# A change to a kernel

A Trainium2 kernel in raw Bass. Each change is traced through the code before it is run; then its result is given, and at the end why.

## The inputs

From the reference program:

~~~python
D_MODEL = 1024
BATCH = 1
SEQ = 256
DEPTH = 1
CONV_DIM = 512
CONV_WIDTH = 31
CONV_GROUPS = 8
N_HEADS = 8
HEAD_DIM = 64
ATTN_DIM = N_HEADS * HEAD_DIM
Q_BLOCK = 128
N_EXPERTS = 64
TOP_K = 8
N_GROUPS = 8
TOPK_GROUPS = 4
EXPERT_DIM = 256
SHARED_DIM = 256
ROUTED_SCALE = 2.5
TOKEN_CHUNK_MAX = 1024
EPS = 1e-6
OFF_CONV = 0
OFF_Q = OFF_CONV + 2 * CONV_DIM
OFF_K = OFF_Q + ATTN_DIM
OFF_V = OFF_K + ATTN_DIM
OFF_F = OFF_V + ATTN_DIM
OFF_GC = OFF_F + N_HEADS
OFF_GA = OFF_GC + D_MODEL
IN_COLS = OFF_GA + D_MODEL
kernel_name = "hybrid_conformer_fox_moe_block"
_drawn_inputs = setup_inputs
def setup_inputs(seed: int = 0) -> dict:
    key = jax.random.key(seed)
    ks = jax.random.split(key, 24)
    L, D = DEPTH, D_MODEL
    f32 = jnp.float32
    def nrm(k, shape, scale):
        return jax.random.normal(k, shape, f32) * scale
    return {
        "x": nrm(ks[0], (BATCH, SEQ, D), 1.0),
        "c": nrm(ks[1], (BATCH, D), 1.0),
        "w_ada": nrm(ks[2], (L, D, 6 * D), 0.1 * D ** -0.5),
        "b_ada": nrm(ks[3], (L, 6 * D), 0.02),
        "norm1_g": 1.0 + nrm(ks[4], (L, D), 0.02),
        "w_in": nrm(ks[5], (L, D, IN_COLS), D ** -0.5),
        "w_dw": nrm(ks[6], (L, CONV_WIDTH, CONV_DIM), CONV_WIDTH ** -0.5),
        "b_dw": nrm(ks[7], (L, CONV_DIM), 0.02),
        "conv_gn_g": 1.0 + nrm(ks[8], (L, CONV_DIM), 0.02),
        "conv_gn_b": nrm(ks[9], (L, CONV_DIM), 0.02),
        "w_conv_out": nrm(ks[10], (L, CONV_DIM, D), CONV_DIM ** -0.5),
        "q_norm_g": 1.0 + nrm(ks[11], (L, HEAD_DIM), 0.02),
        "k_norm_g": 1.0 + nrm(ks[12], (L, HEAD_DIM), 0.02),
        "b_forget": 2.0 + nrm(ks[13], (L, N_HEADS), 0.1),
        "w_attn_out": nrm(ks[14], (L, ATTN_DIM, D), ATTN_DIM ** -0.5),
        "w_out": nrm(ks[15], (L, D, D), D ** -0.5),
        "norm2_g": 1.0 + nrm(ks[16], (L, D), 0.02),
        "w_router": nrm(ks[17], (L, D, N_EXPERTS), D ** -0.5),
        "router_bias": nrm(ks[18], (L, N_EXPERTS), 0.01),
        "w_experts_gate_up": nrm(ks[19], (L, N_EXPERTS, D, 2 * EXPERT_DIM), D ** -0.5),
        "w_experts_down": nrm(ks[20], (L, N_EXPERTS, EXPERT_DIM, D), EXPERT_DIM ** -0.5),
        "w_shared_gate_up": nrm(ks[21], (L, D, 2 * SHARED_DIM), D ** -0.5),
        "w_shared_down": nrm(ks[22], (L, SHARED_DIM, D), SHARED_DIM ** -0.5),
    }
def setup_inputs(seed=0):
    import zlib
    import numpy as np
    out = dict(_drawn_inputs(seed))
    spreads = {}
    factors = {'b_ada': 3.036,
     'norm1_g': 8.0,
     'w_dw': 2.863,
     'b_dw': 8.0,
     'conv_gn_g': 8.0,
     'conv_gn_b': 8.0,
     'q_norm_g': 8.0,
     'k_norm_g': 8.0,
     'b_forget': 8.0,
     'w_attn_out': 3.801,
     'norm2_g': 8.0,
     'router_bias': 6.606}
    for name, (base, spread) in spreads.items():
        noise = np.random.default_rng([zlib.crc32(name.encode()), seed]).standard_normal(out[name].shape)
        drawn = base * np.exp(spread * noise) if base else spread * noise
        out[name] = __import__('jax').numpy.asarray(drawn.astype(out[name].dtype))
    for name, factor in factors.items():
        out[name] = (out[name] * factor).astype(out[name].dtype)
    return out
~~~

## The kernel

This version passes the check below. Parts that the changes do not touch are left out, as marked.

~~~python
import concourse.bass as bass
from concourse import mybir
from contextlib import ExitStack
def hybrid_conformer_fox_moe_block(
    nc, x, c, w_ada, b_ada, norm1_g, w_in, w_dw, b_dw, conv_gn_g, conv_gn_b, w_conv_out, q_norm_g,
    k_norm_g, b_forget, w_attn_out, w_out, norm2_g, w_router, router_bias, w_experts_gate_up,
    w_experts_down, w_shared_gate_up, w_shared_down, out,
):
    fp32, fp32r, i32, bf16 = mybir.dt.float32, mybir.dt.float32r, mybir.dt.int32, mybir.dt.bfloat16
    ALU = mybir.AluOpType
    ACT = mybir.ActivationFunctionType
    AX = mybir.AxisListType.X
    PART = 128
    SEQ, D = x.shape[1], x.shape[2]
    TH = SEQ // PART
    KD = D // PART
    TAPS, CONV = w_dw.shape[1], w_dw.shape[2]
    KC = CONV // PART
    HEADS, HD = b_forget.shape[1], q_norm_g.shape[1]
    E, F = w_experts_gate_up.shape[1], w_experts_down.shape[2]
    KF = F // PART
    ATT = HEADS * HD
    OFF_Q = 2 * CONV
    OFF_F = OFF_Q + 3 * ATT
    OFF_G = OFF_F + HEADS
    GROUPS, EPG, TOPG, TOPK = 8, 8, 4, 8
    ROUTED_SCALE = 2.5
    EPS = 1e-6
    W = 512
    SLOTS = SEQ * TOPK
    PADDED = SLOTS + PART
    NW = 4
    CAND = 2 * E
    T_START, T_EXP = 2, 2 + CAND
    GU, DN = KD * 2 * F, KF * D
    SLOTW = GU + DN
    NBUF = 5
    BUFW = KD * W
    NEG = -1.0e30
    LOWEST = -87.0
    WHOLE = 8388608.0
    ctx = ExitStack()
    with ctx:
        def sb(name, shape, dt=fp32):
            return ctx.enter_context(nc.sbuf_tensor(name, shape, dt))
        def sem(name):
            return ctx.enter_context(nc.semaphore(name))
        with nc.sbuf_tensor("ring", [PART, 4 * SLOTW], fp32) as ring:
            pass
        with nc.sbuf_tensor("first_weights", [PART, (NW - 1) * SLOTW], fp32) as first_weights:
            with nc.sbuf_tensor("split", [PART, SLOTW], fp32r) as split:
                pass
        raw = sb("raw", [PART, NW * SLOTW])
        with ExitStack() as early:
            def sbe(name, shape, dt=fp32):
                return early.enter_context(nc.sbuf_tensor(name, shape, dt))
# ... lines 57 to 74 left out
        hT = sb("hT", [PART, KD, PART])
        aT = sb("aT", [PART, KF, PART])
        early_rest = sb("early_rest", [PART, 9 * PART])
        work = sb("work", [PART, KD * PADDED])
        xs = sb("xs", [PART, TH, D])
        gate2 = sb("gate2", [PART, D])
        SI = sb("SI", [PART, TH, PART])
        ST = sb("ST", [PART, SEQ], fp32r)
        iota = sb("iota", [PART, PADDED])
# ... lines 84 to 90 left out
        def view(t, at, n, k=None):
            v = t[:, at:at + n]
            return v if k is None else v.rearrange("p (k n) -> p k n", k=k)
        TAIL = NBUF * BUFW
        IN_SPLIT = TAIL - (NW - 1) * SLOTW
# ... lines 96 to 119 left out
        AU = view(misc, 0, 1024, KC)
        BU = view(misc, 1024, 1024, KC)
# ... lines 122 to 130 left out
        probT = view(work, 13184, 768, 2)
        h2T = view(work, 10368, 2048, KD)
        sq2 = view(work, 0, 2 * D, TH)
        shT = hT[:, 0:4, :].rearrange("p (m k) n -> p m (k n)", m=2)
        shg = hT[:, 4:8, :].rearrange("p (m k) n -> p m (k n)", m=2)
        r = {n: work[:, 3072 + 128 * i:3200 + 128 * i].rearrange("p (t e) -> p t e", t=TH)
             for i, n in enumerate(("z", "s", "b", "e", "m", "rep", "sel"))}
# ... lines 138 to 162 left out
        SS = split[:, 0:IN_SPLIT].rearrange("p (b t s) -> p b t s", b=2, t=TH)
        hs = work[:, :].rearrange("p (k s) -> p k s", k=KD)
        act = sg
        bank = [ctx.enter_context(nc.psum_tensor(f"bank{i}", [PART, W], fp32)) for i in range(8)]
        acc = bank[4:8]
        psU, psY, psM = bank[0], bank[1:3], bank[3]
        def cols(w, n):
            return w[0, :, n:n + W].rearrange("(k p) n -> p k n", p=PART)
# ... lines 171 to 180 left out
        (AOUT, COUT, WOUT, SHGU, SHD) = (21, 22, 23, 25, 26)
        MOD = [order.index(("mod", j)) for j in range(4)]
        ADA2 = [order.index(("ada", j)) for j in range(8)]
        UNIT_PIECE = [order.index(("in", u // 2)) for u in range(18)]
        def used_by():
            done = {"mod": lambda j: (mod_rows, j + 1), "in": lambda j: (unit_done, 2 * j + 2),
                    "ada": lambda j: (adac_ready, j + 1)}
            users = [done[kind](j) for kind, j in order]
            return users + [(ya_done, 4), (yc_done, 4), (mo_done, 3), (mo_done, 4), (sgu_done, 2), (shared_done, 1)]
        def piece(n):
            k, m = pieces[n].shape[1:]
            return view(ring, (n % NBUF) * BUFW, k * m, k)
        def w_gu(b):
            return view(raw, b * SLOTW, GU, KD)
        def w_dn(b):
            return view(raw, b * SLOTW + GU, DN, KF)
# ... lines 197 to 203 left out
        cst, pool_chain, sel_ready, aug_zero, iota_ready, pad_ready = map(sem, (
            "cst", "pool_chain", "sel_ready", "aug_zero", "iota_ready", "pad_ready"))
# ... lines 206 to 226 left out
        h2_ready, h2T_ps, h2T_ready, logit_done, sgu_done, shg_ready, shT_ready = map(sem, (
            "h2_ready", "h2T_ps", "h2T_ready", "logit_done", "sgu_done", "shg_ready", "shT_ready"))
        cnt_done, left_ready, tcol_ready, tally_ps, tally_in, tally_ready = map(sem, (
            "cnt_done", "left_ready", "tcol_ready", "tally_ps", "tally_in", "tally_ready"))
# ... lines 231 to 233 left out
        E_ready, m1_done, SS_ready, gather_ps, gather_out_act, gather_out_dve, tabs_ready = map(sem, (
            "E_ready", "m1_done", "SS_ready", "gather_ps", "gather_out_act", "gather_out_dve", "tabs_ready"))
        big_gu, trio_gu, big_dn, trio_dn, h2r_hi, h2r_lo = map(sem, (
            "big_gu", "trio_gu", "big_dn", "trio_dn", "h2r_hi", "h2r_lo"))
        hT_ready, silu_done, act_ready, t_done, aT_ready, si_ready, sit_done, st_ready = map(sem, (
            "hT_ready", "silu_done", "act_ready", "t_done", "aT_ready", "si_ready", "sit_done", "st_ready"))
        y_hi, y_lo, shared_done, all_done, fin_gated, fin_dve, fin_pool = map(sem, (
            "y_hi", "y_lo", "shared_done", "all_done", "fin_gated", "fin_dve", "fin_pool"))
        BIG, MID, SMALL = 1, 2, (0, 3)
        TRIO_COLS = [(MID, 0), (MID, 32), (SMALL[0], 64), (SMALL[1], 96)]
        TRIO_WINDOWS = [(MID, 0, 64), (SMALL[0], 64, 32), (SMALL[1], 96, 32)]
        def trio_rank(s, g, n_big, n_trio):
            return n_big + g if s == MID else n_big + n_trio + 2 * g + SMALL.index(s)
        def loop_counts(engine):
            n_trio = engine.value_load(tab[0:1, 0:1], min_val=2, max_val=19)
            n_big = engine.value_load(tab[0:1, 1:2], min_val=3, max_val=E - 1)
            return n_trio, n_big
        def window_of(engine, j):
            return engine.value_load(tab[0:1, bass.ds(j + T_START, 1)], min_val=0, max_val=SLOTS)
        def expert_of(engine, j):
            return engine.value_load(tab[0:1, bass.ds(j + T_EXP, 1)], min_val=0, max_val=E - 1)
        MOD_B = [1, 2, 3, 4]
        H1T_B = [5, 6, 7, 0]
        UNIT_B = [1, 2, 3, 4]
        UNITS = ["g", "g", "a", "a", "q", "q", "k", "k", "v", "v"] + ["m"] * 8
        S_B, PT_B, O_B, M_B = [0, 1, 3, 5], 2, 4, [6, 7]
        MEAN_B = [6, 5]
# ... lines 261 to 263 left out
        def _(sp):
            sp.dma_start(crow, c[0].rearrange("(k p) -> k p", p=PART)).then_inc(c_in, 16)
            sp.dma_start(bada[0:PART:32, :, :], b_ada[0].rearrange("(q k n) -> q k n", q=4, k=3)).then_inc(bada_in, 16)
            sp.dma_start(xs[:, :, :], x[0].rearrange("(t p) d -> p t d", p=PART)).then_inc(x_in, 16)
            users = used_by()
            for n in range(len(pieces)):
                if n >= NBUF:
                    sp.wait_ge(*users[n - NBUF])
                    sp.wait_ge(piece_in[n % NBUF], 16 * (n // NBUF))
                sp.dma_start(piece(n), pieces[n]).then_inc(piece_in[n % NBUF], 16)
            def load_gu(b, e):
                sp.dma_start(w_gu(b), w_experts_gate_up[0, bass.ds(e, 1), :, :].rearrange(
                    "o (p k) n -> p (o k) n", p=PART)).then_inc(gu_in[b], 16)
            def load_dn(b, e):
                sp.dma_start(w_dn(b), w_experts_down[0, bass.ds(e, 1), :, :].rearrange(
                    "o (p k) n -> p (o k) n", p=PART)).then_inc(dn_in[b], 16)
            sp.wait_ge(*users[COUT])
            sp.wait_ge(*users[WOUT])
            sp.wait_ge(*users[WOUT + 1])
            sp.wait_ge(tabs_ready, 1)
            e = expert_of(sp, 0)
            load_gu(BIG, e)
            load_dn(BIG, e)
            sp.wait_ge(tally_ready, 1)
            n_trio, n_big = loop_counts(sp)
            for s in (MID,) + SMALL:
                e = expert_of(sp, trio_rank(s, 0, n_big, n_trio))
                if s == SMALL[0]:
                    sp.wait_ge(*users[SHGU])
                    sp.wait_ge(*users[SHD])
                if s == SMALL[1]:
                    sp.wait_ge(gather_ps, 4 * KD)
                load_gu(s, e)
                load_dn(s, e)
            def load_big(g):
                e = expert_of(sp, g)
                sp.wait_ge(big_gu, g)
                load_gu(BIG, e)
                sp.wait_ge(big_dn, g)
                load_dn(BIG, e)
            with sp.Fori(1, n_trio) as g:
                load_big(g)
                es = [expert_of(sp, trio_rank(s, g, n_big, n_trio)) for s in (MID,) + SMALL]
                sp.wait_ge(trio_gu, g)
                for s, e in zip((MID,) + SMALL, es):
                    load_gu(s, e)
                sp.wait_ge(trio_dn, g)
                for s, e in zip((MID,) + SMALL, es):
                    load_dn(s, e)
            with sp.Fori(n_trio, n_big) as g:
                load_big(g)
            for t in range(TH):
                for n in range(2):
                    sp.wait_ge((fin_pool, fin_dve)[t], n + 1)
                    sp.dma_start(out[0, t * PART:(t + 1) * PART, n * W:(n + 1) * W],
                                 xs[:, t, n * W:(n + 1) * W]).then_inc(out_done, 16)
            sp.wait_ge(out_done, 16 * TH * 2)
        @block.gpsimd
        def _(pool):
            chain = [0]
            def link(ins):
                chain[0] += 1
                ins.then_inc(pool_chain, 1)
                pool.wait_ge(pool_chain, chain[0])
# ... lines 328 to 378 left out
            pool.iota(iota[:, :], pattern=[[1, PADDED]], base=0, channel_multiplier=0,
                      allow_small_or_imprecise_dtypes=True).then_inc(iota_ready, 1)
            pool.wait_ge(iota_ready, 1)
            pool.wait_ge(left_ready, 1)
# ... lines 383 to 391 left out
            link(pool.tensor_scalar(na, na, many[:, 1:2], other, ALU.max, ALU.max))
            pool.tensor_scalar(tab[0:1, 1:2], nb, 1.0, na, ALU.add, ALU.max).then_inc(tally_ready, 1)
            pool.wait_ge(SS_ready, 8)
            pool.wait_ge(tabs_ready, 1)
            pool.memset(hs[:, :, SLOTS:PADDED], 0.0).then_inc(pad_ready, 1)
            for i in range(2):
                pool.wait_ge(fin_gated, i + 1)
                xo = xs[:, 0, i * W:(i + 1) * W]
                pool.tensor_tensor(xo, xo, iota[:, i * W:(i + 1) * W], ALU.add).then_inc(fin_pool, 1)
        @block.scalar
        def _(a):
            chain = [0]
            def link(ins):
                chain[0] += 1
                ins.then_inc(act_chain, 1)
                a.wait_ge(act_chain, chain[0])
# ... lines 408 to 413 left out
            for i, g in enumerate((q_norm_g, k_norm_g)):
                for half in range(2):
                    a.dma_start(qkrow[i:i + 1, half * HD:(half + 1) * HD], g).then_inc(row_in, 16)
            a.dma_start(bf[:, :], b_forget[0].rearrange("(h o) -> h o", o=1)).then_inc(bf_in, 16)
            with nc.allow_non_contiguous_dma(reason="eight columns of w_in"):
# ... lines 419 to 433 left out
            def ada_out(j):
                dst = (gate1, shift2, G2, gate2[:, :])[j // 2][:, (j % 2) * W:(j % 2) * W + W]
                a.wait_ge(ada_done, j + 1)
                a.activation(dst, bank[ADA2_B[j]][:, :], ACT.Identity if j // 2 == 2 else ACT.Copy,
                             bias=1.0 if j // 2 == 2 else 0.0).then_inc(ada2_out, 1)
            for u, kind in enumerate(UNITS[:10]):
# ... lines 440 to 456 left out
                if u == 7:
                    a.wait_ge(fpart_done, 1)
                    a.activation(fpart, bank[5][:, 0:SEQ], ACT.Copy).then_inc(fpart_out, 1)
                if u in (1, 4, 5, 6, 7, 8, 9):
                    ada_out({1: 0, 4: 2, 5: 3, 6: 4, 7: 5, 8: 6, 9: 7}[u])
# ... lines 462 to 471 left out
            def gate_out(h):
                a.wait_ge(unit_done, 10 + h + 1)
                a.activation(gates[:, 2 * h:2 * h + 2, :], bank[M_B[h % 2]][:, :].rearrange("p (k n) -> p k n", k=2),
                             ACT.Copy).then_inc(unit_out_act, 1)
            def head_exp(h):
                a.wait_ge(max_done, 2 * h + 2)
                if h >= 2:
                    a.wait_ge(pT_done, h - 1)
                ps, o = bank[S_B[h % 4]], 6 if h % 2 == 0 else 10
                a.activation(prob[:, h % 2, 0:PART], ps[:, 0:PART], ACT.Exp, bias=st2[:, o:o + 1],
                             accum_out=st2[:, o + 2:o + 3])
                a.activation(prob[:, h % 2, PART:3 * PART], ps[:, PART:3 * PART], ACT.Exp, bias=st2[:, o + 1:o + 2],
                             accum_out=st2[:, o + 3:o + 4]).then_inc(exp_done, 1)
# ... lines 485 to 507 left out
            def exp_z(t):
                a.wait_ge(z_ready, t + 1)
                a.activation(r["e"][:, t], r["z"][:, t], ACT.Exp, scale=-1.0).then_inc(ez_ready, 1)
            def h2_hi(t):
                a.wait_ge(h2_ready, 2 * t + 2)
                a.activation(h2r[0][:, t, :], h2[:, t, :], ACT.Copy).then_inc(h2r_hi, 1)
            for t in range(TH):
                a.wait_ge(x1_ready, 2 * t + 2)
# ... lines 516 to 523 left out
                for i in range(2):
                    a.wait_ge(h2T_ps, 2 * t + i + 1)
                    a.activation(h2T[:, 4 * i:4 * i + 4, t * PART:(t + 1) * PART],
                                 bank[4 + 2 * t + i][:, :].rearrange("p (k n) -> p k n", k=4), ACT.Copy).then_inc(h2T_ready, 1)
            h2_hi(1)
            exp_z(1)
            a.wait_ge(sgu_done, 1)
            a.activation(shg, bank[1][:, :].rearrange("p (k n) -> p k n", k=2), ACT.Silu).then_inc(shg_ready, 1)
            a.wait_ge(tally_ps, 1)
            a.activation(many, bank[6][0:1, 0:3], ACT.Copy).then_inc(tally_in, 1)
            a.wait_ge(tabs_ready, 1)
            a.wait_ge(tally_ready, 1)
            n_trio, n_big = loop_counts(a)
            for i in range(0, 4 * KD, 2):
                a.wait_ge(gather_ps, i + 1)
                a.activation(hs[:, i % KD, (i // KD) * W:(i // KD) * W + W], bank[0][:, :], ACT.Copy).then_inc(gather_out_act, 1)
            a.wait_ge(gather_out_dve, 2 * KD)
            a.wait_ge(gather_out_act, 2 * KD)
            a.wait_ge(pad_ready, 1)
            def big_input(g):
                p = window_of(a, g)
                a.activation(hT[:, :, :], hs[:, :, bass.ds(p, PART)], ACT.Copy).then_inc(hT_ready, 1)
            def trio_input(g):
                for s, c, n in TRIO_WINDOWS:
                    p = window_of(a, trio_rank(s, g, n_big, n_trio))
                    ins = a.activation(hT[:, :, c:c + n], hs[:, :, bass.ds(p, n)], ACT.Copy)
                ins.then_inc(hT_ready, 1)
            def gate():
                a.activation(sg[:, :].rearrange("s (k f) -> s f k", k=KF), psU[:, 0:F].rearrange("s (f k) -> s f k", k=KF),
                             ACT.Silu).then_inc(silu_done, 1)
            def turned(i):
                a.wait_ge(t_done, i + 1)
                a.activation(aT[:, :, :], psM[:, 0:F].rearrange("p (k n) -> p k n", k=KF), ACT.Copy).then_inc(aT_ready, 1)
            def outputs(i, down, count):
                a.wait_ge(down, count)
                a.wait_ge(st_ready, i + 2)
                for n in range(2):
                    a.activation(y2[:, 0, n * W:(n + 1) * W], psY[n][:, :], ACT.Copy, scale=wcol[:, 0:1]).then_inc(y_hi, 1)
            big_input(0)
            with a.Fori(0, n_trio) as g:
                a.wait_ge(big_gu, g + 1)
                gate()
# ... lines 566 to 580 left out
        def _(v):
            chain = [0]
            def link(ins):
                chain[0] += 1
                ins.then_inc(dve_chain, 1)
                v.wait_ge(dve_chain, chain[0])
            def rstd(t=0, n=TH):
                v.tensor_scalar(st2[:, 2 + t:2 + t + n], st2[:, t:t + n], 1.0 / D, EPS, ALU.mult, ALU.add).then_inc(sqrt_in, 1)
            def rstd2(done, t=0, n=TH):
                ms, root, r0, e, r1 = (st2[:, c + t:c + t + n] for c in (2, 4, 6, 8, 14))
                v.wait_ge(sqrt_out, done)
                link(v.reciprocal(r0, root))
                link(v.tensor_tensor(e, r0, r0, ALU.mult))
                link(v.tensor_tensor(e, e, ms, ALU.mult))
                link(v.tensor_scalar(e, e, -0.5, 1.5, ALU.mult, ALU.add))
                link(v.tensor_tensor(r1, r0, e, ALU.mult))
# ... lines 597 to 624 left out
            def mod_row_out(j):
                v.wait_ge(mod_rows, j + 1)
                v.tensor_copy(mod_row[:, j, :], bank[MOD_B[j]][:, :]).then_inc(mod_rows_out, 1)
            def mod_column(j):
                ks = slice(4 * (j // 2), 4 * (j // 2) + 4)
                b = bank[MOD_B[j]]
                v.wait_ge(mod_cols, j + 1)
                if j % 2 == 0:
                    link(v.tensor_tensor(modt[:, ks], b[:, 0:4], g1col[:, ks], ALU.mult))
                    v.tensor_tensor(G1[:, ks], modt[:, ks], b_scale[:, ks], ALU.add).then_inc(mod_ready, 1)
                else:
                    v.tensor_tensor(shift1[:, ks], b[:, 0:4], b_shift[:, ks], ALU.add).then_inc(mod_ready, 1)
            def h1_out(i):
                v.wait_ge(mod_ready, i + 1)
                v.wait_ge(h1T_ps, i + 1)
                for kk in range(2):
                    k = 2 * i + kk
                    v.tensor_scalar(h1T[:, k, :], bank[H1T_B[i]][:, kk * SEQ:(kk + 1) * SEQ], G1[:, k:k + 1],
                                    shift1[:, k:k + 1], ALU.mult, ALU.add).then_inc(h1T_dve, 1)
# ... lines 644 to 656 left out
            def gated(u):
                v.wait_ge(unit_done, u + 1)
                v.wait_ge(unit_out_act, u - 1)
                k = 2 * (u - 2)
                v.tensor_tensor(upad[:, k:k + 2, TAPS - 1:TAPS - 1 + SEQ],
                                bank[UNIT_B[u % 4]][:, :].rearrange("p (k n) -> p k n", k=2),
                                gsig[:, k:k + 2, :], ALU.mult).then_inc(unit_out_dve, 1)
# ... lines 664 to 672 left out
            def taps(n):
                first, last = taps_done[0], min(taps_done[0] + n, TAPS)
                taps_done[0] = last
                if first == last:
                    return
                with v.Fori(first, last) as j:
                    for k in range(KC):
                        v.wait_ge(conv_step, (j - 1) * KC + k + 1)
                        v.scalar_tensor_tensor(cacc[:, k, :], upad[:, k, bass.ds(j, SEQ)], convc[:, k, bass.ds(j, 1)],
                                               cacc[:, k, :], ALU.mult, ALU.add).then_inc(conv_step, 1)
# ... lines 683 to 711 left out
            def head_max(h):
                ps = bank[S_B[h % 4]]
                v.wait_ge(s_done, h + 1)
                o = 6 if h % 2 == 0 else 10
                v.tensor_reduce(st2[:, o:o + 1], ps[:, 0:PART], AX, ALU.max, negate=True).then_inc(max_done, 1)
                v.tensor_reduce(st2[:, o + 1:o + 2], ps[:, PART:3 * PART], AX, ALU.max, negate=True).then_inc(max_done, 1)
            def head_norm(h):
                o = 8 if h % 2 == 0 else 12
                v.wait_ge(exp_done, h + 1)
                link(v.reciprocal(st2[:, o:o + 2], st2[:, o:o + 2]))
                v.tensor_scalar(prob[:, h % 2, 0:PART], prob[:, h % 2, 0:PART], st2[:, o:o + 1], None, ALU.mult)
                v.tensor_scalar(prob[:, h % 2, PART:3 * PART], prob[:, h % 2, PART:3 * PART], st2[:, o + 1:o + 2],
                                None, ALU.mult).then_inc(p_ready, 1)
            def head_pT(h):
                v.wait_ge(pT_done, h + 1)
                if h >= 2:
                    v.wait_ge(o_done, h - 1)
                v.tensor_copy(probT[:, h % 2, :], bank[PT_B][:, 0:3 * PART]).then_inc(pT_out, 1)
            def head_out(h):
                if h % 2 == 1:
                    v.wait_ge(o_done, h + 1)
                    v.tensor_copy(oT[:, h // 2, :], bank[O_B][:, 0:SEQ]).then_inc(o_out, 1)
# ... lines 734 to 784 left out
            def h2_lo(t):
                v.wait_ge(h2r_hi, t + 1)
                v.wait_ge(h2T_ps, 2 * t + 2)
                v.tensor_tensor(h2r[1][:, t, :], h2[:, t, :], h2r[0][:, t, :].bitcast(fp32), ALU.subtract).then_inc(h2r_lo, 1)
            def clip(t):
                v.wait_ge(logit_done, t + 1)
                v.tensor_scalar(r["z"][:, t], bank[3 * t][:, 0:E], LOWEST, None, ALU.max).then_inc(z_ready, 1)
# ... lines 792 to 867 left out
            def emat(q):
                qs = slice(q * W, (q + 1) * W)
                link(v.tensor_scalar(Emat[:, qs], iota[0:E, qs], eend[:, 0:1], None, ALU.is_ge))
                v.scalar_tensor_tensor(Emat[:, qs], iota[0:E, qs], ecum[:, 0:1], Emat[:, qs].bitcast(fp32),
                                       ALU.is_ge, ALU.subtract).then_inc(E_ready, 1)
# ... lines 873 to 876 left out
            def select(q):
                for t in range(TH):
                    v.wait_ge(m1_done, 2 * q + t + 1)
                    if q >= 2:
                        v.wait_ge(gather_ps, KD * (q - 1))
                    v.tensor_tensor(SS[:, q % 2, t, :], bank[(6 if q == 0 else 2) + t][:, :], iota[:, q * W:(q + 1) * W],
                                    ALU.is_equal).then_inc(SS_ready, 1)
            select(0)
            v.wait_ge(shg_ready, 1)
            v.wait_ge(sgu_done, 2)
            v.tensor_tensor(shT, shg, bank[2][:, :].rearrange("p (k n) -> p k n", k=2), ALU.mult).then_inc(shT_ready, 1)
            for t in range(TH):
                v.tensor_scalar(wt[:, t, :], wt[:, t, :], st2[:, t:t + 1], ROUTED_SCALE, ALU.mult, ALU.mult)
            v.wait_ge(tally_ready, 1)
            for q in range(4):
                for i in range(KD * q + 1, KD * (q + 1), 2):
                    if i == KD * q + 3 and q < 3:
                        emat(q + 1)
                    if i == KD * q + 5 and q < 3:
                        select(q + 1)
                    v.wait_ge(gather_ps, i + 1)
                    v.tensor_copy(hs[:, i % KD, q * W:(q + 1) * W], bank[1][:, :]).then_inc(gather_out_dve, 1)
            n_trio, n_big = loop_counts(v)
            v.wait_ge(gather_ps, 4 * KD)
            v.tensor_scalar(ST[:, :], iota[:, 0:SEQ], 0.0, None, ALU.mult).then_inc(st_ready, 1)
            def select_tokens(p, e, c, n):
                for t in range(TH):
                    ins = v.tensor_scalar(SI[:, t, c:c + n], iota[:, bass.ds(p, n)], slotm[:, t, bass.ds(e, 1)],
                                          wt[:, t, bass.ds(e, 1)], ALU.is_equal, ALU.mult)
                return ins
            def big_si(g):
                select_tokens(window_of(v, g), expert_of(v, g), 0, PART).then_inc(si_ready, 1)
            def trio_si(g):
                for s, c, n in TRIO_WINDOWS:
                    j = trio_rank(s, g, n_big, n_trio)
                    ins = select_tokens(window_of(v, j), expert_of(v, j), c, n)
                ins.then_inc(si_ready, 1)
            def product(i):
                v.wait_ge(silu_done, i + 1)
                v.tensor_tensor(act[:, :].rearrange("s (k f) -> s k f", k=KF), sg[:, :].rearrange("s (k f) -> s k f", k=KF),
                                psU[:, F:2 * F].rearrange("s (f k) -> s k f", k=KF), ALU.mult).then_inc(act_ready, 1)
                v.wait_ge(sit_done, i + 1)
                v.tensor_scalar(ST[:, :], psU[:, 0:SEQ], 0.0, None, ALU.is_gt)
                v.reduce_sum(wcol[:, 0:1], psU[:, 0:SEQ], AX).then_inc(st_ready, 1)
            def outputs(i):
                for n in range(2):
                    v.wait_ge(y_hi, i * 2 + n + 1)
                    v.scalar_tensor_tensor(y2[:, 1, n * W:(n + 1) * W], psY[n][:, :], wcol[:, 0:1],
                                           y2[:, 0, n * W:(n + 1) * W].bitcast(fp32), ALU.mult, ALU.subtract).then_inc(y_lo, 1)
            v.tensor_scalar(y2[:, :, :], iota[:, 0:2 * D].rearrange("p (s d) -> p s d", s=2), 0.0, None,
                            ALU.mult).then_inc(y_lo, 2)
            big_si(0)
            with v.Fori(0, n_trio) as g:
# ... lines 930 to 937 left out
                big_si(g + 1)
                outputs(g + n_trio)
            for i in range(2 * TH):
                t, n = divmod(i, 2)
                v.wait_ge(all_done, i + 1)
                v.tensor_tensor(iota[:, i * W:(i + 1) * W], acc[i][:, :], gate2[:, n * W:(n + 1) * W], ALU.mult).then_inc(fin_gated, 1)
                if i >= 2:
                    v.wait_ge(fin_gated, i + 1)
                    xo = xs[:, t, n * W:(n + 1) * W]
                    v.tensor_tensor(xo, xo, iota[:, i * W:(i + 1) * W], ALU.add).then_inc(fin_dve, 1)
        @block.tensor
        def _(pe):
            mm, tr = nc.tensor.matmul, nc.tensor.transpose
            def arrived(n):
                pe.wait_ge(piece_in[n % NBUF], 16 * (n // NBUF + 1))
                return piece(n)
# ... lines 954 to 956 left out
            def ada(j):
                b = bank[ADA2_B[j - 4]]
                pe.wait_ge(adac_pool, j - 3)
                mm(b[:, :], ones[:, :], adac[:, j % 2, :], start=True, stop=True).then_inc(ada_done, 1)
            pe.wait_ge(row_in, 16 * 8)
            pe.wait_ge(vec_in, 32)
# ... lines 963 to 967 left out
            def mod_piece(j):
                w, b = arrived(MOD[j]), bank[MOD_B[j]]
                for k in range(KD):
                    ins = mm(b[32 * (k % 4):32 * (k % 4) + 32, :], sc_pad[:, k, :], w[:, k, :], start=(k < 4), stop=(k >= 4))
                ins.then_inc(mod_rows, 1)
            def mod_columns(j):
                pe.wait_ge(mod_rows_out, j + 1)
                for m in range(4):
                    ins = mm(bank[MOD_B[j]][:, m:m + 1], mod_row[:, j, m * PART:(m + 1) * PART], ones[:, 0:1], start=True, stop=True)
                ins.then_inc(mod_cols, 1)
# ... lines 978 to 996 left out
            def project_in(u, halves):
                w = piece(UNIT_PIECE[u])
                b = bank[UNIT_B[u % 4] if u < 10 else M_B[u % 2]]
                for kk in halves:
                    m = 2 * (u % 2) + kk
                    for k in range(KD):
                        ins = mm(b[:, kk * SEQ:(kk + 1) * SEQ], w[:, k, m * PART:(m + 1) * PART],
                                 h1T[:, k, :], start=(k == 0), stop=(k == KD - 1))
                if kk == 1:
                    ins.then_inc(unit_done, 1)
            def forget_and_stats():
                pe.wait_ge(sel_ready, 1)
                pe.wait_ge(fpart_out, 1)
                mm(bank[5][0:HEADS, 0:SEQ], fsel[:, :], fpart, start=True, stop=True).then_inc(f_done, 1)
                pe.wait_ge(unit_out_act, 6)
                for k in range(2 * KC):
                    q = 32 * (k % 4)
                    ins = mm(bank[6][q:q + 32, 0:SEQ], headsum[:, k, :], qksq[:, k, :], start=(k < 4), stop=(k >= 4))
                ins.then_inc(qkstat, 1)
# ... lines 1016 to 1070 left out
            def transposes(h):
                pe.wait_ge(p_ready, h + 1)
                if h >= 1:
                    pe.wait_ge(pT_out, h)
                for i in range(3):
                    o = i * PART
                    ins = tr(bank[PT_B][:, o:o + PART], prob[:, h % 2, o:o + PART], ident[:, :])
                ins.then_inc(pT_done, 1)
            def values(p):
                b = bank[O_B]
                pe.wait_ge(pT_out, 2 * p + 2)
                if p >= 1:
                    pe.wait_ge(o_out, p)
                for c, pc, t, first in ((0, 0, 0, True), (PART, PART, 0, True), (PART, SEQ, 1, False)):
                    for h in (2 * p, 2 * p + 1):
                        base = 64 * (h % 2)
                        ins = mm(b[base:base + HD, c:c + PART], v_sb[:, t, h * HD:(h + 1) * HD], probT[:, h % 2, pc:pc + PART],
                                 start=first, stop=(c == 0 or not first))
                ins.then_inc(o_done, 2)
# ... lines 1090 to 1096 left out
            def gate_half(i):
                u = 10 + i // 2
                if i % 2 == 0:
                    arrived(UNIT_PIECE[u])
                    if u >= 12:
                        pe.wait_ge(unit_out_act, 8 + u - 11)
                project_in(u, (i % 2,))
# ... lines 1104 to 1125 left out
            def project(w, src, i, done):
                for kk in range(2):
                    m = 2 * i + kk
                    for k in range(KC):
                        ins = mm(bank[3 + i][:, kk * SEQ:(kk + 1) * SEQ], w[:, k, m * PART:(m + 1) * PART],
                                 src[:, k, :], start=(k == 0), stop=(k == KC - 1))
                ins.then_inc(done, 1)
# ... lines 1133 to 1161 left out
            def h2_turned(t):
                for i in range(2):
                    pe.wait_ge(h2_ready, 2 * t + i + 1)
                    for kk in range(4):
                        k = 4 * i + kk
                        ins = tr(bank[4 + 2 * t + i][:, kk * PART:(kk + 1) * PART], h2[:, t, k * PART:(k + 1) * PART], ident[:, :])
                    ins.then_inc(h2T_ps, 1)
            def router_logits(t):
                for k in range(KD):
                    if k % 4 == 0:
                        pe.wait_ge(h2T_ready, 2 * t + k // 4 + 1)
                    ins = mm(bank[3 * t][:, 0:E], h2T[:, k, t * PART:(t + 1) * PART], router[:, k, :], start=(k == 0), stop=(k == KD - 1))
                ins.then_inc(logit_done, 1)
            def shared_up(t, m, ks=range(KD)):
                for k in ks:
                    ins = mm(bank[1 + m // 2][:, (m % 2) * SEQ + t * PART:(m % 2) * SEQ + (t + 1) * PART],
                             wsh[:, k, m * PART:(m + 1) * PART], h2T[:, k, t * PART:(t + 1) * PART], start=(k == 0), stop=(k == KD - 1))
                return ins
# ... lines 1180 to 1213 left out
            pe.wait_ge(tcol_ready, 3)
            mm(bank[6][0:1, 0:3], ones[:, 0:1], tcol, start=True, stop=True).then_inc(tally_ps, 1)
            shared_up(0, 3, range(0, 4))
            pe.wait_ge(tabs_ps_in, 1)
            mm(bank[7][0:1, 0:CAND], startv, perm, start=True, stop=True)
            mm(bank[7][0:1, CAND:2 * CAND], expc[:, :], perm, start=True, stop=True).then_inc(tabs_ps, 1)
            shared_up(0, 3, range(4, KD))
            pe.wait_ge(slotT_out, 1)
            for t in range(TH):
                ins = tr(bank[3][0:E, t * PART:(t + 1) * PART], slotm[:, t, :], ident[:, :])
            ins.then_inc(slotT_ps, 1)
            shared_up(1, 2)
            def shared_down():
                w = arrived(SHD)
                pe.wait_ge(shT_ready, 1)
                for t in range(TH):
                    for n in range(2):
                        for k in range(KF):
                            ins = mm(acc[2 * t + n][:, :], shT[:, k, t * PART:(t + 1) * PART], w[:, k, n * W:(n + 1) * W],
                                     start=(k == 0), stop=False)
                ins.then_inc(shared_done, 1)
            def select(q):
                pe.wait_ge(E_ready, q + 1)
                for t in range(TH):
                    if q >= 1:
                        pe.wait_ge(SS_ready, 2 * (q - 1) + t + 1)
                    mm(bank[(6 if q == 0 else 2) + t][:, :], slotT[:, t * PART:(t + 1) * PART], Emat[:, q * W:(q + 1) * W],
                       start=True, stop=True).then_inc(m1_done, 1)
            pe.wait_ge(tally_in, 1)
            pe.wait_ge(tabs_ready, 1)
            select(0)
            shared_up(1, 3).then_inc(sgu_done, 1)
            for q in range(4):
                pe.wait_ge(SS_ready, 2 * q + 2)
                if q == 0:
                    pe.wait_ge(h2r_lo, 2)
                if q == 1:
                    shared_down()
                for k in range(KD):
                    i = q * KD + k
                    if k == KD // 2 and q < 3:
# ... lines 1255 to 1257 left out
                    if i >= 2:
                        pe.wait_ge((gather_out_act, gather_out_dve)[i % 2], i // 2)
                    for s in range(2):
                        for t in range(TH):
                            ins = mm(bank[i % 2][:, :], h2r[s][:, t, k * PART:(k + 1) * PART], SS[:, q % 2, t, :],
                                     start=(s == t == 0), stop=(s == 1 and t == TH - 1))
                    ins.then_inc(gather_ps, 1)
            pe.wait_ge(gather_out_act, 2 * KD)
            pe.wait_ge(gather_out_dve, 2 * KD)
            PASSES = [(t, n, s) for t in range(TH) for n in range(2) for s in range(2)]
            def scatter(passes, stop=False):
                for t, n, s in passes:
                    ins = mm(acc[2 * t + n][:, :], ST[:, t * PART:(t + 1) * PART], y2[:, s, n * W:(n + 1) * W],
                             start=False, stop=(stop and s == 1))
                return ins
            def both(i):
                pe.wait_ge(y_lo, i * 2 + 2)
                scatter(PASSES[:5])
                pe.wait_ge(act_ready, i + 1)
                for k in range(KF):
                    ins = tr(psM[:, k * PART:(k + 1) * PART], act[:, k * PART:(k + 1) * PART], ident[:, :])
                ins.then_inc(t_done, 1)
                scatter(PASSES[5:])
                pe.wait_ge(si_ready, i + 1)
                for t in range(TH):
                    ins = tr(psU[:, t * PART:(t + 1) * PART], SI[:, t, :], ident[:, :])
                ins.then_inc(sit_done, 1)
                pe.wait_ge(aT_ready, i + 1)
            def big(i, g):
                wg, wd = w_gu(BIG), w_dn(BIG)
                pe.wait_ge(hT_ready, i + 1)
                pe.wait_ge(st_ready, i + 1)
                pe.wait_ge(gu_in[BIG], g * 16 + 16)
                for k in range(KD):
                    ins = mm(psU[:, :], hT[:, k, :], wg[:, k, :], start=(k == 0), stop=(k == KD - 1))
                ins.then_inc(big_gu, 1)
                both(i)
                pe.wait_ge(dn_in[BIG], g * 16 + 16)
                for n in range(2):
                    for k in range(KF):
                        ins = mm(psY[n][:, :], aT[:, k, :], wd[:, k, n * W:(n + 1) * W], start=(k == 0), stop=(k == KF - 1))
                ins.then_inc(big_dn, 1)
            def trio(i, g):
                pe.wait_ge(hT_ready, i + 1)
                pe.wait_ge(st_ready, i + 1)
                for s in (MID,) + SMALL:
                    pe.wait_ge(gu_in[s], g * 16 + 16)
                for k in range(KD):
                    for s, c in TRIO_COLS:
                        ins = mm(psU[c:c + 32, :], hT[:, k, c:c + 32], w_gu(s)[:, k, :], start=(k == 0), stop=(k == KD - 1))
                ins.then_inc(trio_gu, 1)
                both(i)
                for s in (MID,) + SMALL:
                    pe.wait_ge(dn_in[s], g * 16 + 16)
                for n in range(2):
                    for k in range(KF):
                        for s, c in TRIO_COLS:
                            ins = mm(psY[n][c:c + 32, :], aT[:, k, c:c + 32], w_dn(s)[:, k, n * W:(n + 1) * W],
                                     start=(k == 0), stop=(k == KF - 1))
                ins.then_inc(trio_dn, 1)
            pe.wait_ge(tally_ready, 1)
            n_trio, n_big = loop_counts(pe)
            with pe.Fori(0, n_trio) as g:
                big(g * 2, g)
                trio(g * 2 + 1, g)
            with pe.Fori(n_trio, n_big) as g:
                big(g + n_trio, g)
            pe.wait_ge(st_ready, n_big + n_trio + 1)
            pe.wait_ge(y_lo, n_big * 2 + n_trio * 2 + 2)
            for i in range(2 * TH):
                scatter(PASSES[2 * i:2 * i + 2], stop=True).then_inc(all_done, 1)
_INS = ["x", "c", "w_ada", "b_ada", "norm1_g", "w_in", "w_dw", "b_dw", "conv_gn_g", "conv_gn_b", "w_conv_out",
        "q_norm_g", "k_norm_g", "b_forget", "w_attn_out", "w_out", "norm2_g", "w_router", "router_bias",
        "w_experts_gate_up", "w_experts_down", "w_shared_gate_up", "w_shared_down"]
def kernel(**inputs):
# ... lines 1333 to 1338 left out
    for name in _INS:
        a = _np.ascontiguousarray(inputs[name])
        arrays[f"in_{name}_dram"] = a
        args.append(nc.dram_tensor(f"in_{name}_dram", a.shape, _mybir.dt.from_np(a.dtype), kind="ExternalInput").ap())
    out = nc.dram_tensor("out_dram", inputs["x"].shape, _mybir.dt.float32, kind="ExternalOutput").ap()
# ... lines 1344 to 1346 left out
~~~

## The check

Each version is built for the chip and then run in the instruction-level simulator with its race detector on. The run must end, and the outputs must be finite and agree with the reference within bounds. A version can fail by a data race, a semaphore race, a deadlock, NaN or inf, wrong values, a read of memory that it has not written, or a refusal by the build. The simulator fills memory that was never written with NaN and refuses most reads of bytes that still belong to an earlier tile. The race detector takes semaphore waits and drains, with what follows from them, as order. Queue order serves between TensorE's matmuls and transposes, except in the row-tile case below; on another engine it does not order a compute instruction's write after an earlier compute instruction's read, whatever the distance. It also counts as data races, when nothing orders them, two engines on one PSUM bank and 32-partition quadrant, reads included; two matmuls from different row tiles of one tiling mode into one bank and quadrant; and two Pool instructions in which different Q7 cores both read or both write the same 16 partitions, the cores being counted from each operand's start partition. A wait on an engine's compute instruction covers its earlier compute instructions. Most reads of SBUF or PSUM bytes last written under another tensor's name are refused, padding included.

## Change 1, to the kernel above

~~~diff
--- before.py
+++ after.py
@@ -235,6 +235,7 @@
             "E_ready", "m1_done", "SS_ready", "gather_ps", "gather_out_act", "gather_out_dve", "tabs_ready"))
         big_gu, trio_gu, big_dn, trio_dn, h2r_hi, h2r_lo = map(sem, (
             "big_gu", "trio_gu", "big_dn", "trio_dn", "h2r_hi", "h2r_lo"))
+        hT_half = sem("hT_half")
         hT_ready, silu_done, act_ready, t_done, aT_ready, si_ready, sit_done, st_ready = map(sem, (
             "hT_ready", "silu_done", "act_ready", "t_done", "aT_ready", "si_ready", "sit_done", "st_ready"))
         y_hi, y_lo, shared_done, all_done, fin_gated, fin_dve, fin_pool = map(sem, (
@@ -286,20 +287,21 @@
             load_dn(BIG, e)
             sp.wait_ge(tally_ready, 1)
             n_trio, n_big = loop_counts(sp)
-            for s in (MID,) + SMALL:
-                e = expert_of(sp, trio_rank(s, 0, n_big, n_trio))
-                if s == SMALL[0]:
-                    sp.wait_ge(*users[SHGU])
-                    sp.wait_ge(*users[SHD])
-                if s == SMALL[1]:
-                    sp.wait_ge(gather_ps, 4 * KD)
-                load_gu(s, e)
-                load_dn(s, e)
+            es = [expert_of(sp, trio_rank(s, 0, n_big, n_trio)) for s in (MID,) + SMALL]
+            load_gu(MID, es[0])
+            load_dn(MID, es[0])
+            sp.wait_ge(*users[SHGU])
+            load_gu(SMALL[0], es[1])
+            sp.wait_ge(gather_ps, 4 * KD)
+            load_gu(SMALL[1], es[2])
+            sp.wait_ge(*users[SHD])
+            load_dn(SMALL[0], es[1])
+            load_dn(SMALL[1], es[2])
             def load_big(g):
                 e = expert_of(sp, g)
                 sp.wait_ge(big_gu, g)
                 load_gu(BIG, e)
-                sp.wait_ge(big_dn, g)
+                sp.wait_ge(big_dn, g * 2)
                 load_dn(BIG, e)
             with sp.Fori(1, n_trio) as g:
                 load_big(g)
@@ -307,13 +309,13 @@
                 sp.wait_ge(trio_gu, g)
                 for s, e in zip((MID,) + SMALL, es):
                     load_gu(s, e)
-                sp.wait_ge(trio_dn, g)
+                sp.wait_ge(trio_dn, g * 2)
                 for s, e in zip((MID,) + SMALL, es):
                     load_dn(s, e)
             with sp.Fori(n_trio, n_big) as g:
                 load_big(g)
-            for t in range(TH):
-                for n in range(2):
+            for n in range(2):
+                for t in range(TH):
                     sp.wait_ge((fin_pool, fin_dve)[t], n + 1)
                     sp.dma_start(out[0, t * PART:(t + 1) * PART, n * W:(n + 1) * W],
                                  xs[:, t, n * W:(n + 1) * W]).then_inc(out_done, 16)
@@ -395,9 +397,9 @@
             pool.wait_ge(tabs_ready, 1)
             pool.memset(hs[:, :, SLOTS:PADDED], 0.0).then_inc(pad_ready, 1)
             for i in range(2):
-                pool.wait_ge(fin_gated, i + 1)
+                pool.wait_ge(fin_gated, 2 * i + 1)
                 xo = xs[:, 0, i * W:(i + 1) * W]
-                pool.tensor_tensor(xo, xo, iota[:, i * W:(i + 1) * W], ALU.add).then_inc(fin_pool, 1)
+                pool.tensor_tensor(xo, xo, iota[:, 2 * i * W:(2 * i + 1) * W], ALU.add).then_inc(fin_pool, 1)
         @block.scalar
         def _(a):
             chain = [0]
@@ -534,15 +536,25 @@
             a.wait_ge(tabs_ready, 1)
             a.wait_ge(tally_ready, 1)
             n_trio, n_big = loop_counts(a)
+            def big_half(p, half, done):
+                ks = slice(half * (KD // 2), (half + 1) * (KD // 2))
+                a.activation(hT[:, ks, :], hs[:, ks, bass.ds(p, PART)], ACT.Copy).then_inc(done, 1)
+            def big_input(g):
+                p = window_of(a, g)
+                big_half(p, 0, hT_half)
+                big_half(p, 1, hT_ready)
+            p0 = window_of(a, 0)
             for i in range(0, 4 * KD, 2):
+                if i == 4 * KD - 2:
+                    a.wait_ge(pad_ready, 1)
+                    a.wait_ge(gather_out_dve, 2 * KD - 2)
+                    a.wait_ge(gather_out_act, 2 * KD - 1)
+                    big_half(p0, 0, hT_half)
                 a.wait_ge(gather_ps, i + 1)
                 a.activation(hs[:, i % KD, (i // KD) * W:(i // KD) * W + W], bank[0][:, :], ACT.Copy).then_inc(gather_out_act, 1)
             a.wait_ge(gather_out_dve, 2 * KD)
             a.wait_ge(gather_out_act, 2 * KD)
-            a.wait_ge(pad_ready, 1)
-            def big_input(g):
-                p = window_of(a, g)
-                a.activation(hT[:, :, :], hs[:, :, bass.ds(p, PART)], ACT.Copy).then_inc(hT_ready, 1)
+            big_half(p0, 1, hT_ready)
             def trio_input(g):
                 for s, c, n in TRIO_WINDOWS:
                     p = window_of(a, trio_rank(s, g, n_big, n_trio))
@@ -555,11 +567,10 @@
                 a.wait_ge(t_done, i + 1)
                 a.activation(aT[:, :, :], psM[:, 0:F].rearrange("p (k n) -> p k n", k=KF), ACT.Copy).then_inc(aT_ready, 1)
             def outputs(i, down, count):
-                a.wait_ge(down, count)
                 a.wait_ge(st_ready, i + 2)
                 for n in range(2):
+                    a.wait_ge(down, count * 2 + n - 1)
                     a.activation(y2[:, 0, n * W:(n + 1) * W], psY[n][:, :], ACT.Copy, scale=wcol[:, 0:1]).then_inc(y_hi, 1)
-            big_input(0)
             with a.Fori(0, n_trio) as g:
                 a.wait_ge(big_gu, g + 1)
                 gate()
@@ -938,10 +949,10 @@
                 big_si(g + 1)
                 outputs(g + n_trio)
             for i in range(2 * TH):
-                t, n = divmod(i, 2)
+                n, t = divmod(i, 2)
                 v.wait_ge(all_done, i + 1)
-                v.tensor_tensor(iota[:, i * W:(i + 1) * W], acc[i][:, :], gate2[:, n * W:(n + 1) * W], ALU.mult).then_inc(fin_gated, 1)
-                if i >= 2:
+                v.tensor_tensor(iota[:, i * W:(i + 1) * W], acc[2 * t + n][:, :], gate2[:, n * W:(n + 1) * W], ALU.mult).then_inc(fin_gated, 1)
+                if t == 1:
                     v.wait_ge(fin_gated, i + 1)
                     xo = xs[:, t, n * W:(n + 1) * W]
                     v.tensor_tensor(xo, xo, iota[:, i * W:(i + 1) * W], ALU.add).then_inc(fin_dve, 1)
@@ -1223,15 +1234,14 @@
                 ins = tr(bank[3][0:E, t * PART:(t + 1) * PART], slotm[:, t, :], ident[:, :])
             ins.then_inc(slotT_ps, 1)
             shared_up(1, 2)
-            def shared_down():
+            def shared_down(outs):
                 w = arrived(SHD)
                 pe.wait_ge(shT_ready, 1)
-                for t in range(TH):
-                    for n in range(2):
-                        for k in range(KF):
-                            ins = mm(acc[2 * t + n][:, :], shT[:, k, t * PART:(t + 1) * PART], w[:, k, n * W:(n + 1) * W],
-                                     start=(k == 0), stop=False)
-                ins.then_inc(shared_done, 1)
+                for t, n in outs:
+                    for k in range(KF):
+                        ins = mm(acc[2 * t + n][:, :], shT[:, k, t * PART:(t + 1) * PART], w[:, k, n * W:(n + 1) * W],
+                                 start=(k == 0), stop=False)
+                return ins
             def select(q):
                 pe.wait_ge(E_ready, q + 1)
                 for t in range(TH):
@@ -1248,7 +1258,9 @@
                 if q == 0:
                     pe.wait_ge(h2r_lo, 2)
                 if q == 1:
-                    shared_down()
+                    shared_down(((0, 0), (0, 1), (1, 0)))
+                    pe.wait_ge(tally_ready, 1)
+                    n_trio, n_big = loop_counts(pe)
                 for k in range(KD):
                     i = q * KD + k
                     if k == KD // 2 and q < 3:
@@ -1262,8 +1274,7 @@
                             ins = mm(bank[i % 2][:, :], h2r[s][:, t, k * PART:(k + 1) * PART], SS[:, q % 2, t, :],
                                      start=(s == t == 0), stop=(s == 1 and t == TH - 1))
                     ins.then_inc(gather_ps, 1)
-            pe.wait_ge(gather_out_act, 2 * KD)
-            pe.wait_ge(gather_out_dve, 2 * KD)
+            shared_down(((1, 1),)).then_inc(shared_done, 1)
             PASSES = [(t, n, s) for t in range(TH) for n in range(2) for s in range(2)]
             def scatter(passes, stop=False):
                 for t, n, s in passes:
@@ -1285,10 +1296,12 @@
                 pe.wait_ge(aT_ready, i + 1)
             def big(i, g):
                 wg, wd = w_gu(BIG), w_dn(BIG)
-                pe.wait_ge(hT_ready, i + 1)
+                pe.wait_ge(hT_half, g + 1)
                 pe.wait_ge(st_ready, i + 1)
                 pe.wait_ge(gu_in[BIG], g * 16 + 16)
                 for k in range(KD):
+                    if k == KD // 2:
+                        pe.wait_ge(hT_ready, i + 1)
                     ins = mm(psU[:, :], hT[:, k, :], wg[:, k, :], start=(k == 0), stop=(k == KD - 1))
                 ins.then_inc(big_gu, 1)
                 both(i)
@@ -1296,7 +1309,7 @@
                 for n in range(2):
                     for k in range(KF):
                         ins = mm(psY[n][:, :], aT[:, k, :], wd[:, k, n * W:(n + 1) * W], start=(k == 0), stop=(k == KF - 1))
-                ins.then_inc(big_dn, 1)
+                    ins.then_inc(big_dn, 1)
             def trio(i, g):
                 pe.wait_ge(hT_ready, i + 1)
                 pe.wait_ge(st_ready, i + 1)
@@ -1314,18 +1327,17 @@
                         for s, c in TRIO_COLS:
                             ins = mm(psY[n][c:c + 32, :], aT[:, k, c:c + 32], w_dn(s)[:, k, n * W:(n + 1) * W],
                                      start=(k == 0), stop=(k == KF - 1))
-                ins.then_inc(trio_dn, 1)
-            pe.wait_ge(tally_ready, 1)
-            n_trio, n_big = loop_counts(pe)
+                    ins.then_inc(trio_dn, 1)
             with pe.Fori(0, n_trio) as g:
                 big(g * 2, g)
                 trio(g * 2 + 1, g)
             with pe.Fori(n_trio, n_big) as g:
                 big(g + n_trio, g)
             pe.wait_ge(st_ready, n_big + n_trio + 1)
-            pe.wait_ge(y_lo, n_big * 2 + n_trio * 2 + 2)
-            for i in range(2 * TH):
-                scatter(PASSES[2 * i:2 * i + 2], stop=True).then_inc(all_done, 1)
+            for n in range(2):
+                pe.wait_ge(y_lo, n_big * 2 + n_trio * 2 + n + 1)
+                for t in range(TH):
+                    scatter([(t, n, 0), (t, n, 1)], stop=True).then_inc(all_done, 1)
 _INS = ["x", "c", "w_ada", "b_ada", "norm1_g", "w_in", "w_dw", "b_dw", "conv_gn_g", "conv_gn_b", "w_conv_out",
         "q_norm_g", "k_norm_g", "b_forget", "w_attn_out", "w_out", "norm2_g", "w_router", "router_bias",
         "w_experts_gate_up", "w_experts_down", "w_shared_gate_up", "w_shared_down"]
~~~

### Trace

1. The hunks in order:
   - New semaphore `hT_half`.
   - SP start loads: the SHGU, `gather_ps` and SHD waits now guard `load_gu(0)`, `load_gu(3)` and the two `load_dn` apart; `big_dn` and `trio_dn` are waited at `g * 2`.
   - Output stores run n outer, t inner.
   - Pool end: `fin_gated` at `2 * i + 1`, iota slot `2 * i`.
   - ACT: `big_input` is split into halves over k of `hT`. The first half of window 0 moves into the gather loop at i = 30; the `pad_ready` wait moves with it.
   - ACT `outputs`: one wait per n, `count * 2 + n - 1`.
   - DVE end: `n, t = divmod(i, 2)`, bank `acc[2 * t + n]`.
   - PE: `shared_down` is cut into three outputs at q = 1 and (1, 1) after the gather; `loop_counts` moves to q = 1; the two gather_out waits go; `big` waits `hT_half`, then `hT_ready` at k = 4; `big_dn`/`trio_dn` rise per n; the closing scatter is n outer.

2. SP loads. SLOTW = 4096 + 2048 = 6144 and BUFW = 4096. SHGU is piece 25, ring slot 0, columns 0 to 4096, which is the gate-up part of raw slot 0. SHD is piece 26, ring slot 1, 2 * 1024 columns at 4096 to 6144, the down part of slot 0. `load_gu(SMALL[0])` follows `users[SHGU]` and `load_dn(SMALL[0])` follows `users[SHD]`, so each overwrite is behind its last reader. Slot 3 begins at column 18432, where `SS` lies; its load follows `gather_ps` 32. These hold.

3. Can the later `shared_done` hang SP? It rises after i = 31 on PE and needs `shT_ready` and piece 26, both independent of these loads. `tally_ready` at q = 1 comes from Pool after `left_ready` and `tally_in`; the Pool lines in between are partly left out, but the printed Pool waits on `SS_ready` stand after `tally_ready`. No cycle shows.

4. Down counts. Each pass now gives two increments. ACT with count g+1 waits 2g+1 for n = 0 and 2g+2 for n = 1. SP waits `g * 2` before reloading, which is all of g passes. While PE writes `psY[1]` (bank 2), ACT and DVE may read `psY[0]` (bank 1): different banks, so no collision. The loop bodies in ACT (lines 566 to 580) are left out.

5. Closing order. i = 0..3 gives (n, t) = (0,0), (0,1), (1,0), (1,1). PE scatters in that order into `acc[2t+n]`, and DVE reads the same bank. Pool i = 0 waits 1 and reads iota slot 0; i = 1 waits 3 and reads slot 2, both t = 0. DVE takes t = 1, slots 1 and 3. With T passes, `y_lo` is 2 + 2T at the end, so 2T + 1 covers half 0 of the last pass and 2T + 2 half 1. SP stores wait `fin_pool`/`fin_dve` at n + 1. Consistent.

6. First half of window 0 on ACT. It reads `hs[:, 0:4, p..p+128]`; the last writes to k = 0..3 are i = 24..27. `gather_out_dve` 14 covers odd i up to 27 and `gather_out_act` 15 covers even i up to 28. `pad_ready` covers the tail columns. The reads are closed.

7. What bytes does that half write, and who still reads them? The destination is `hT[:, 0:4, :]`. The view `shT = hT[:, 0:4, :].rearrange(...)` is the same bytes under the same tensor name; `shg` is `hT[:, 4:8]`. PE reads `shT[:, k, t * PART:(t + 1) * PART]` in `shared_down`. For t = 1, k = 0 that is `hT[:, 1]`, and for k = 1 it is `hT[:, 3]`.

8. When does PE read it? Three outputs run at q = 1, before i = 8. PE signals `gather_ps` after each gather, and ACT's evacuation 28 waits on 29, so those reads precede ACT's write. The fourth, `shared_down(((1, 1),))`, is issued after the i = 31 gather. ACT's write needs only `gather_out_act` 15 (i = 28 evacuated), `gather_out_dve` 14 and `pad_ready`. It waits on neither `shared_done` nor `gather_ps` 31. So nothing orders PE's read of `hT[:, 1]` and `hT[:, 3]` before ACT's overwrite.

9. Does something order them the other way? PE's `hT_half` wait is inside `big`, after this read. PE at i = 30 waits `gather_out_act` 15, which ACT raises before `big_half`. So neither order exists: a write and a read of the same SBUF bytes on two engines. In time, ACT may write while PE runs gathers 30 and 31, and then the (1, 1) output multiplies gathered tokens in place of the shared activation.

10. The removed PE waits. `pe.wait_ge(gather_out_act, 2 * KD)` kept `psU`, which is bank 0, from being rewritten before ACT's read at i = 30. What stands in its place? `hT_half` 1 is raised by an ACT instruction before that read. `st_ready` 1 comes from DVE after `gather_ps` 32; the printed DVE lines have no wait on `gather_out_act`. `gu_in[BIG]` comes from an earlier load. `hT_ready` 1, which does follow `gather_out_act` 16, is waited only at k = 4. So k = 0..3 write bank 0, all four quadrants, unordered with ACT's read of bank 0: the Trainium skill's PSUM page counts a TensorE write against a ScalarE read of one bank and quadrant as a collision. Bank 1 is safer: DVE's i = 31 copy comes before the `st_ready` instruction on DVE, and `psY` is written after that wait.

11. Later passes: `hT_half` g + 1 matches one rise per big pass, and `hT_ready` i + 1 at k = 4 covers both halves. The ACT guard on rewriting `hT` lies in left-out lines.

12. Weighing. Two unordered pairs stand on printed lines: ACT's write of `hT[:, 0:4]` against PE's late read of `shT`, and PE's write of bank 0 against ACT's evacuation of i = 30. The first is met first and lacks order on every schedule; wrong sums in the (1, 1) output would be its effect, but the race is expected to be reported before any comparison. The forecast is a data race.

Verdict before the run: it fails with a data race (chance of passing: 3 in 100).

### Result

The version failed with a data race.

~~~text
RaceCondition: Single-core race (core 0)
READ(hT) without proper synchronization with prior op WRITE(hT) which is Activation instruction #111, but this READ is only synchronized with Activation instructions through #110.
Prior Instruction I-791 : ACT Activation out=[dt.float32@hT_set:[[1024, 128], [1, 512]]] in=[dt.float32@work_set:R[Activation_tmp_789][[17408, 128], [2176, 4], [1, 128]], 0, 1, 0] func=ActivationFunctionType.Copy  update:S[hT_half]++1
Current Instruction I-3645 :  PE Matmult wait:S[shT_ready]>=1 out=[dt.float32@bank7_set:[[512, 128], [1, 512]]] in=[dt.float32@ring_set+4608:[[24576, 128], [1, 512]], dt.float32@hT_set+128:[[1024, 128], [1, 128]]] start_tensor_calc=True stop_tensor_calc=False tile_size=(128, 128) tile_position=(0, 0) 
~~~

## Trying a fix

Steps 7 to 9 found it: PE's I-3645 reads `hT_set+128` into bank7, the (1, 1) output; ACT's I-791, instruction #111, overwrites it, while PE is synchronized only through #110. Step 10's bank 0 pair is the same slip and is mended too.

~~~diff
--- before.py
+++ after.py
@@ -550,4 +550,5 @@
                     a.wait_ge(gather_out_dve, 2 * KD - 2)
                     a.wait_ge(gather_out_act, 2 * KD - 1)
+                    a.wait_ge(shared_done, 1)
                     big_half(p0, 0, hT_half)
                 a.wait_ge(gather_ps, i + 1)
@@ -1268,4 +1269,6 @@
                             pe.wait_ge(shT_ready, 1)
                         select(q + 1)
+                    if i == 4 * KD - 2:
+                        shared_down(((1, 1),)).then_inc(shared_done, 1)
                     if i >= 2:
                         pe.wait_ge((gather_out_act, gather_out_dve)[i % 2], i // 2)
@@ -1275,5 +1278,5 @@
                                      start=(s == t == 0), stop=(s == 1 and t == TH - 1))
                     ins.then_inc(gather_ps, 1)
-            shared_down(((1, 1),)).then_inc(shared_done, 1)
+            pe.wait_ge(gather_out_act, 2 * KD)
             PASSES = [(t, n, s) for t in range(TH) for n in range(2) for s in range(2)]
             def scatter(passes, stop=False):
~~~

ACT's first half now waits `shared_done`, raised before gather 30 without needing that half, so no cycle arises. PE waits `gather_out_act` 16 before `psU` is written; ACT reaches it after `gather_ps` 31. Bank 1 keeps its order through `st_ready`. No count changes, since `shared_done` still rises once. The remaining risk is a second fault in the halved down counts or in the loop bodies left out, which the first race would have hidden. Chance of passing: 85 in 100.

The patched version passed the check.

The passing run shows no race found with both waits in place. It tested neither hunk alone, so the bank 0 wait is not proven necessary by a run, and the patched version was not run on a chip. The patch cures the fault. It gives up running the (1, 1) output behind the last gather. Placed before gather 28 instead, that output would be ordered by ACT's wait for `gather_ps` 29; this is read from the code and was not run.

## Why change 1 failed

An overwrite must be ordered after the last read of the same bytes, under whichever view the read is made. The engines are unsynchronized except through semaphores, the Trainium skill's architecture page says, so a chip could multiply gathered tokens in the (1, 1) output; that was not run. Before the change, all four shared outputs were computed at q = 1, and `big_input(0)` ran after the gather.

PSUM adds a rule by bank and quadrant: PE may not write bank 0 while ACT still reads it. Before the change two waits kept those apart: the removed `gather_out_act` wait at 2 * KD, and the `hT_ready` wait ahead of k = 0, since ACT raised it after its read of bank 0. The change removed the one and moved the other to k = 4.

The trace in hindsight. The forecast was right. Steps 7 to 9 decided it: shared bytes, a late read, no wait either way. The counts of step 6 hold. The result settles the timing that step 9 left open: in the simulated schedule the write came first. Step 10's second fault, PE rewriting bank 0 before ACT's i = 30 evacuation, was not reached by the message; the patched version does not have it, since it waits for `gather_out_act` 2 * KD. Steps 3, 4 and 11 left lines not shown open, and the passing run found no fault in them.

To carry over. When a change issues a producer's write earlier or a consumer's read later, resolve every view to its tensor and check that each overwrite is ordered after the last reader of the aliased bytes; and for each wait removed or moved later, name what still orders the accesses it kept apart, in PSUM by bank and quadrant.
